# A change to a kernel

A Trainium2 kernel in raw Bass. Each change is traced through the code before it is run; then its result is given, and at the end why.

## The inputs

From the reference program:

~~~python
D_MODEL = 1024
BATCH = 1
SEQ = 512
DEPTH = 1
GRID_W = 64
CTX_LEN = 256
MIX_WIDTH = D_MODEL
POOL_WIDTH = MIX_WIDTH // 2
N_POOL_GROUPS = 4
POOL_GROUP_DIM = POOL_WIDTH // N_POOL_GROUPS
POOL_WINDOWS = (2, 4, 8, 16)
ATTN_WIDTH = MIX_WIDTH - POOL_WIDTH
N_HEADS = 8
HEAD_DIM = ATTN_WIDTH // N_HEADS
NA_KH = 8
NA_KW = 16
NA_QB = 16
NA_KB = 32
NA_NCB = GRID_W // NA_QB
D_FF = 4 * D_MODEL
N_MOD = 6
EPS = 1e-6
N_MEM = 256
MLA_HEADS = 4
QK_NOPE = 128
QK_ROPE = 64
QK_HEAD = QK_NOPE + QK_ROPE
V_HEAD = 128
Q_LORA = 384
KV_LORA = 256
ROPE_THETA = 10000.0
Q_BLOCK = 128
HG_HEADS = 4
HG_DK = 128
HG_DV = 128
HG_CHUNK = 64
MEM_HEADS = 4
MEM_HEAD_DIM = 128
MLA_WIDTH = MLA_HEADS * V_HEAD
HG_KWIDTH = HG_HEADS * HG_DK
HG_WIDTH = HG_HEADS * HG_DV
MEM_WIDTH = MEM_HEADS * MEM_HEAD_DIM
MIX_WIDTH_2 = MLA_WIDTH + HG_WIDTH + MEM_WIDTH
D_FF_2 = -(-8 * D_MODEL // (3 * 256)) * 256
IN_WIDTH = Q_LORA + KV_LORA + QK_ROPE + 2 * HG_KWIDTH + 2 * HG_WIDTH + MEM_WIDTH
def setup_inputs(seed=0):
    out = dict(first_inputs(seed))
    for name, value in second_inputs(seed + 1).items():
        if name != "x":
            out[name + "_2"] = value
    return out
def setup_inputs(seed=0):
    import zlib
    import numpy as np
    out = dict(_drawn_inputs(seed))
    spreads = {}
    factors = {'rpb': 8.0,
     'q_a_norm_2': 3.98,
     'mla_q_norm_2': 4.108,
     'mla_k_norm_2': 4.073,
     'hg_lb_logits_2': 8.0,
     'hg_out_norm_2': 4.307,
     'mem_q_norm_2': 3.57,
     'mla_out_norm_2': 3.622,
     'mem_out_norm_2': 3.83,
     'norm_ffn_2': 2.766}
    for name, (base, spread) in spreads.items():
        noise = np.random.default_rng([zlib.crc32(name.encode()), seed]).standard_normal(out[name].shape)
        drawn = base * np.exp(spread * noise) if base else spread * noise
        out[name] = __import__('jax').numpy.asarray(drawn.astype(out[name].dtype))
    for name, factor in factors.items():
        out[name] = (out[name] * factor).astype(out[name].dtype)
    return out
~~~

## The kernel

This version passes the check below. Parts that the changes do not touch are left out, as marked.

~~~python
import itertools
from collections import Counter, namedtuple
import numpy as np
import concourse.bass as bass
from concourse import mybir
F32 = mybir.dt.float32
F32R = mybir.dt.float32r
U8 = mybir.dt.uint8
I32 = mybir.dt.int32
ALU = mybir.AluOpType
ACT = mybir.ActivationFunctionType
AX = mybir.AxisListType.X
# ... lines 13 to 21 left out
    at = 0
# ... lines 23 to 105 left out
FIRST_MLP = [pair for quarter in range(4)
             for pair in [("inner", p) for p in range(max(0, 4 * quarter - 2), 4 * quarter + 2)]
             + [("outer", 4 * quarter + j) for j in range(4 if quarter < 3 else 3)]]
INNER = {i: at for at, (kind, i) in enumerate(FIRST_MLP) if kind == "inner"}
OUTER = {i: at for at, (kind, i) in enumerate(FIRST_MLP) if kind == "outer"}
G = len(FIRST_MLP)
# ... lines 112 to 120 left out
INNER_SUM = {3: 0, 4: 3, 5: 2, 6: 1}
# ... lines 122 to 141 left out
def outer_of(n):
    kind, d = FIRST_MLP[n] if 0 <= n < G else (None, None)
    return d if kind == "outer" else None
# ... lines 145 to 172 left out
def _tables():
    place, split, loads, count, final, key = {}, {}, {}, [], {}, {}
    times = Counter(b[:3] for b in PLAN if b)
    for at, b in enumerate(PLAN):
# ... lines 177 to 188 left out
    for at, b in enumerate(PLAN):
# ... lines 190 to 213 left out
def loaded(n):
    if inner_of(n) is not None:
        p = inner_of(n)
        a, b = ("w_mlp_in", 0, 4 + 2 * p), ("w_mlp_in", 1, 5 + 2 * p)
    elif outer_of(n) is not None:
        quarter, j = divmod(outer_of(n), 4)
        a, b = ("w_mlp_out", 8 * quarter, 2 * j), ("w_mlp_out", 8 * quarter + 1, 2 * j + 1)
    elif gate_of(n) is not None:
        a, b = ("w_up_2", 0, gate_of(n)), ("w_gate_2", 1, gate_of(n))
    else:
        g, j = divmod(down_of(n), 4)
        a, b = ("w_down_2", GROUPS[g][0], 2 * j), ("w_down_2", GROUPS[g][0] + 1, 2 * j + 1)
    return LOADS[PLACE[a] // CB], LOADS[PLACE[b] // CB]
# ... lines 227 to 232 left out
def reach(name, k, m, chunks=NHL):
    n, c = number(name, k, m), PLACE[name, k, m] // CB
    return sum(SPLIT_AT[i] < c + NRAW for i in range(min(n + chunks, len(SPLIT))))
class Queue:
    def __init__(self, engine):
        self.engine, self.met = engine, {}
    def wait_ge(self, sem, value):
        if value > self.met.get(sem.name, 0):
# ... lines 241 to 247 stand in the diff
    "summed root "
    "ones sel silu mod_mm mod_row mod_col mod_ab coef_a mod_acc mod_sum mod_late coef_b coef_c "
    "sq head_sq sums_hi sums_lo add_v add_g hi mult full rest_v rest_g lo "
# ... lines 251 to 253 left out
    "mix y y_sq k_mem v_mem post sq_sum "
    "mk_n relu relu_sq y_full lb_v lb_a "
    "y_part post2 add2 x_copied f_raw sig gate kk q_raw masks angle trig vt_a vt_v "
    "r0_mm r0_cp r0_px r0_v r0_ex r0_a r0_g r1_mm r1_cp r1_px r1_v r1_ex r1_a r1_g "
    "mq roots_mm roots_col gg om_n gg_n "
    "lat qp qp_sq qp_g kg k_sq kg_g rope_mm rope qn qn_sq kn kb k_n col col_sb vl_a vl_v "
    "mix2_hi mix2 part x2_s x2 x2_g x_out "
    "w12 t_w piece_hi piece_v piece_g prod p1 sums ga gu"
).split()
# ... lines 263 to 266 left out
SQ = before(x=8, c=8, xt=8, f=10, h3=8, lat=5, om=4, x2=12)
ADD_V = before(x=4, c=7, m=7, xt=1, s2=16, b=64, h3=1, half=16, x2=1, fs=44)
ADD_G = before(y=7, f=7, lat=3, om=3, x2=3)
SILU = before(c=2, q=4, gg=4, g=22)
Y = before(mix=8, half=30)
Y_SQ = before(m=8, y=8)
SQ_SUM = before(xt=2, h3=2, x2=2)
HI = before(first=16, mix=8, hm=8, h2=12, b=32, h3=16, lat=5, ml=4, form=12, fb=22)
# ... lines 275 to 280 left out
LO = before(b=32, h3=16, lat=5, ml=4, form=8)
H2_HIGH = (0, 1, 2, 4, 5, 7, 8, 10)
H2_SUMS = (3, 6, 9, 11)
# ... lines 284 to 295 stand in the diff
    return 2 * ROOTS.index(name) + 1
def summed(name):
    return SUMMED.index(name) + 1
# ... lines 299 to 319 left out
def _banks():
    of, n, order = {}, 0, range(7)
    def turn(*tiles):
        nonlocal n
        for t in tiles:
            of[t] = order[n % 7]
            n += 1
    turn(*(("w_in", m) for m in range(8)))
    for m in range(8, 12):
        turn(("w_in", m), ("ctx", m), ("pool", m - 8))
    of.update((("w_out", m), b) for m, b in enumerate((6, 0, 4, 5, 1, 2, 3, 6)))
    of.update((("w_mem_kv_2", m), b) for m, b in enumerate((0, 0, 4, 4)))
    of.update((("mem_v", i), b) for i, b in enumerate((5, 1)))
    order, n = (7, 6, 4, 0, 5, 1), 0
    of.update((("w_mlp_in", m), order[2 + m]) for m in range(4))
    of.update((("sum", 0, j), b) for j, b in enumerate((7, 6, 0, 4)))
    of.update((("sum", 1, j), b) for j, b in enumerate((7, 0, 5, 1)))
# ... lines 337 to 344 stand in the diff
    order, n = range(7), 0
    beside = [("w_in_2", m) for m in BESIDE] + [("w_uq_2", m) for m in (4, 5)] + [("rope", 2)]
    beside += [("w_uq_2", m) for m in (0, 1)] + [("rope", 0), ("w_uq_2", 2), ("rope", 1), ("w_uq_2", 3)]
    beside += [("w_ukv_2", m) for m in range(4)] + [("vl", 0), ("vl", 1), ("part", 0), ("part", 1), ("vl", 2), ("vl", 3)]
    of.update((t, 4 + i % 3) for i, t in enumerate(beside))
    of.update((("part", i), 4 + i % 2) for i in range(2, 16))
    of.update((("w_out_2", m), (2 + m) % 8) for m in range(8))
    ring = [2, 3, 4, 5, 6, 7]
    for n in range(G, LAST_PAIR + 1):
        after_odd = n > G and gate_of(n - 1) is not None and gate_of(n - 1) % 2
        for j in range(7 if n == LAST_PAIR else 4):
# ... lines 356 to 360 left out
            of["sum", n, j] = b
    return of
BANK = _banks()
KEY_BANKS = (0, 1, 6, 2)
def build(nc, xt, xn, ctxt, memt, pos, wall, vec, cst, invc, hmask, rpbw, poolw, out):
# ... lines 366 to 369 left out
    K = 1024
    base = 16512
    def at(name, offset, shape, dt=F32):
        return nc.alloc_sbuf_tensor_at(name, shape, dt, offset=base + offset)
    xT = at("xT", 0, [128, 8, 512])
# ... lines 375 to 388 left out
    lb = at("lb", t0 + 6368, [128, 4, 4])
    eps = at("eps", t0 + 6432, [128, 1])
# ... lines 391 to 400 stand in the diff
    turns_, angle = tm[0], tm[1]
    cosT = at("cosT", R + 93 * K, [128, 512])
# ... lines 403 to 415 left out
    rows_ = [at("rows", at_, [128, 2, CB * 128]) for at_ in (0, 8 * K, Q + 18176, R + 46 * K, R, R + 54 * K,
# ... lines 417 to 426 left out
    P1 = [at("P", at_, [128, 2, 512]) for at_ in (Q + 18048, Q + 22144, R + 8 * K)]
    PT1 = [at("PTs", R + 4 * K * i, [128, 2, 512]) for i in range(2)]
    kvM = at("kvM", R, [128, 4, 512])
    kM = kvM[:, 0:2, :].rearrange("p a (b t) -> p (a b) t", t=256)
    vM = kvM[:, 2:4, :]
# ... lines 432 to 440 left out
    ySL = [at("ySL", 4 * K * i, [128, 1024], F32R) for i in range(4)]
    xl = at("xl", R + 92 * K, [128, 256])
# ... lines 443 to 451 stand in the diff
    qH = at("pH", R + 88 * K, [128, 512], F32R)
    qL = at("pL", R + 90 * K, [128, 512], F32R)
# ... lines 454 to 505 left out
    banks = nc.alloc_psum_tensor("bank", [128, 8, 512], F32)
    bank = [banks[:, i, :] for i in range(8)]
# ... lines 508 to 533 left out
    def vc(name, j=0):
        p = VEC[name][0] + j
        return vecs[:, p:p + 1]
# ... lines 537 to 578 left out
    def tensor_program():
# ... lines 580 to 644 left out
        def statistic(name, parts, n=512):
# ... lines 646 to 648 left out
            mm.then_inc(s.summed, 1)
            freed[7] = s.root, logged(name)
        def statistic_of_halves(name, n=512, b=7):
            o = claim(b)
            _, high, low = HALVES[name]
            pe.wait_ge(s.sums_hi, halved(name) + 1)
            pe.wait_ge(s.sums_lo, halved(name))
            matmul(o[:, 0:n], ones_r[:, :], high, start=True, stop=False)
            matmul(o[:, 0:n], ones_r[:, :], low, start=False, stop=True).then_inc(s.summed, 1)
            freed[b] = s.root, logged(name)
# ... lines 659 to 709 left out
        def late_columns():
            pe.wait_ge(s.ident_in, 16)
# ... lines 712 to 734 left out
        mm.then_inc(s.summed, 1)
# ... lines 736 to 764 left out
        for m in range(8, 12):
# ... lines 766 to 772 left out
            pe.wait_ge(s.pool_in, 32)
# ... lines 774 to 811 left out
        def near_values(i):
# ... lines 813 to 818 left out
            if ks % 128:
                pe.wait_ge(s.vo_in, 96)
# ... lines 821 to 903 left out
        def down_form(n, i, f):
# ... lines 905 to 911 left out
            at_ = INNER_SUM[f]
            c = slice(256 * at_, 256 * at_ + 256)
            return fH[:, i, 768:1792][:, c], fSL[i][:, c], s.rest_v, REST.fs + m // 2 * 2 + at_ // 2 + 1
        def result_form(n, i, f):
# ... lines 916 to 921 left out
            at_ = INNER_SUM[f]
# ... lines 923 to 928 left out
        def product_of(n, q, pairs, first, last):
# ... lines 930 to 936 left out
            for i in pairs:
                x_h, x_l, sem, value = form_of(n, i, FORM[q])
                pe.wait_ge(sem, value)
                c = slice(128 * i, 128 * i + 128)
# ... lines 941 to 948 left out
        def first_freed(n):
            p, d = inner_of(n), outer_of(n)
            freed[BANK["sum", n, 0]] = s.sums, 5 * n + 2
            freed[BANK["sum", n, 2]] = s.sums, 5 * n + 1
            if d is not None:
                sem, value = s.y, Y.half + 2 * d
            else:
# ... lines 956 to 964 stand in the diff
                j = SUM_OF[q][0]
                if j not in claimed:
                    claim(BANK["sum", n, j])
# ... lines 968 to 970 left out
                else:
                    product_of(n, q, range(4), True, True).then_inc(s.prod, 1)
                if (n, q) in KEY_PLACE:
                    memory_statistic(KEY_PLACE[n, q])
            if first_out(n):
                for q in FIRST_ORDER:
                    mm = product_of(n, q, (3,), False, q in (2, 3, 4, 6))
                    if q not in (5, 6):
                        mm.then_inc(s.prod, 3 if q == 4 else 1)
# ... lines 980 to 988 left out
        def half_statistic(i):
# ... lines 990 to 993 left out
            matmul(o, ones[:, :], tm[3][:, 256 * i:256 * i + 256], start=False, stop=True).then_inc(s.summed, 1)
            freed[7] = s.root, logged(("post_a", "post_b")[i])
        for i in range(2):
            t = slice(256 * i, 256 * i + 256)
            for m in (6, 7):
# ... lines 999 to 1007 left out
                    if (i, m, k) == (1, 6, 28):
                        half_statistic(0)
# ... lines 1010 to 1017 stand in the diff
            return hH[:, k, :], hL[:, k, :], s.lo, LO.h3 + 8 + k + 1
        def other_half(k, i):
# ... lines 1020 to 1026 left out
        def norm_statistic(k, i):
            if (k, i) in ((3, 3), (5, 3)):
                four_sums(1, y, SQ.h3, (k - 3) // 2)
            if (k, i) == (6, 3):
                pe.wait_ge(s.add_v, ADD_V.h3 + 1)
                statistic("h3", [(tm[2][:, :], 0, 128)])
# ... lines 1033 to 1051 left out
        def recurrence(which):
            ee, aa = EE[which], AA[which]
            for n, h in enumerate((which, which + 2)):
# ... lines 1055 to 1083 left out
                pe.wait_ge(s.cst_in, 16)
# ... lines 1085 to 1117 left out
        def four_heads(name, squares, more=()):
# ... lines 1119 to 1123 left out
            mm.then_inc(s.summed, 1)
# ... lines 1125 to 1169 left out
        def dense(d):
            if d < 28:
# ... lines 1172 to 1178 left out
                if d == 9:
                    pe.wait_ge(s.head_sq, 8)
# ... lines 1181 to 1194 left out
            elif d < 34:
# ... lines 1196 to 1198 left out
                if h == 0:
                    o = claim(7)
                    pe.wait_ge(s.root, rooted("lk"))
# ... lines 1202 to 1242 left out
        def memory_item(i):
            if i < memory.n:
                h, nb = divmod(i, 4)
                pe.wait_ge(s.mq, h + 1)
                pe.wait_ge(s.mk_n, h + 1)
# ... lines 1248 to 1384 left out
    def scalar_program():
# ... lines 1386 to 1414 left out
        def root_of(name, features, dst, sums, n=512, at_=0):
            act.wait_ge(s.summed, summed(name))
            activation(dst[:, 0:n], sums[:, at_:at_ + n], ACT.Ln, bias=eps[:, 0:1], scale=1.0 / features).then_inc(s.root, 1)
            act.wait_ge(s.root, logged(name))
            activation(dst[:, 0:n], dst[:, 0:n], ACT.Exp, scale=-0.5).then_inc(s.root, 1)
        def square(dst, src, sem):
            activation(dst, src, ACT.Square).then_inc(sem, 1)
        def high_sums(name, sem, value):
            act.wait_ge(sem, value)
            copy(HALVES[name][1], HALVES[name][0], s.sums_hi)
# ... lines 1425 to 1474 left out
        nc.scalar.dma_start(cs[:, O_NA:], cst[:, O_NA:]).then_inc(s.cst_in, 16)
# ... lines 1476 to 1493 left out
        def projected(m):
# ... lines 1495 to 1497 left out
            if m < 4:
                activation(up[:, m, 8:520].rearrange("p (r c) -> p c r", c=64),
                           bank[BANK["w_in", m]].rearrange("p (c r) -> p c r", r=8), ACT.Copy).then_inc(s.u, 1)
# ... lines 1501 to 1529 left out
        def near_out(i):
            p, nb = divmod(i, 4)
            if nb == 3:
                act.wait_ge(s.weighed, 2 * i + 2)
                activation(hH[:, 4 + p, :].rearrange("p (r c) -> p c r", c=64),
                           bank[near_sum(i)].rearrange("p (c r) -> p c r", r=8), ACT.Copy).then_inc(s.hi, 1)
# ... lines 1536 to 1558 left out
        def mixer_tile(m):
# ... lines 1560 to 1562 left out
            if m == 0:
                act.wait_ge(s.summed, summed("x"))
# ... lines 1565 to 1570 left out
        act.wait_ge(s.mem_in, 16)
        for j in range(8):
            if j == 0:
                act.wait_ge(s.summed, summed("ctx"))
# ... lines 1575 to 1616 left out
        def piece_high(n, q):
            if q == 0:
                act.wait_ge(s.prod, max(0, 7 * n - (0 if starts(n) else 6)))
                if n == 0:
                    act.wait_ge(raw_in[loaded(n)[0] % NRAW], 16 * (loaded(n)[0] // NRAW + 1))
# ... lines 1622 to 1627 left out
            else:
                act.wait_ge(s.prod, 7 * (n - 1) + q + 1)
# ... lines 1630 to 1639 left out
        def first_product(n):
            act.wait_ge(s.prod, 7 * n + (1 if n == LAST_PAIR else 3))
# ... lines 1642 to 1702 left out
        def forms_free(c):
            if c == 0:
                act.wait_ge(s.rest_g, REST_G.s2 + 4)
            elif c % 4 == 0:
                act.wait_ge(s.prod, outer_done(c // 4 - 1))
# ... lines 1708 to 1718 left out
        def sums_of_form_high(c, side):
            t = slice(512 * side, 512 * side + 512)
            act.wait_ge(s.add_v, ADD_V.b + 4 * c + 3 + side)
            copy(yH[:, c % 4, 768:1792][:, t], yS[c % 4][:, t], s.full)
        def first_result(n, count):
            act.wait_ge(s.post, 16)
            act.wait_ge(s.sums, 5 * n + 3 + count)
            m = 2 * outer_of(n) + 2 - count
            copy(y[:, m, :], sum_bank(n, (1, 3)[count - 1]), s.y)
        def late_high():
# ... lines 1729 to 1744 stand in the diff
                act.wait_ge(s.add_g, ADD_G.f + i - 2)
            square((ysq[i % 2] if i else ysum)[:, :], y[:, Y_ORDER[i], :], s.sq)
        act.wait_ge(s.product, done("w_mlp_in", 7, 1))
# ... lines 1748 to 1750 left out
        act.wait_ge(s.summed, summed("pre_mlp"))
# ... lines 1752 to 1767 left out
        for n in range(G):
            p = inner_of(n - 1)
            c = 1 if n == 0 else None if p is None else p + 2
            first_sums = outer_of(n - 1) is not None and outer_of(n - 1) < 4
# ... lines 1772 to 1774 left out
                sums_of_form_high(c, 1)
                c = None
            elif p is not None:
# ... lines 1778 to 1793 stand in the diff
                first_result(n - 1, 2)
            piece_high(n + 1, 1)
            first_product(n)
            piece_high(n + 1, 2)
            if c is not None:
                sums_of_form_high(c, 0)
            if outer_of(n) == 12:
                late_high()
# ... lines 1802 to 1815 stand in the diff
            elif outer_of(n) < 4:
                first_result(n, 1)
# ... lines 1818 to 1828 left out
        activation(lb[:, 1, :], lb[:, 1, :], ACT.Exp).then_inc(s.lb_a, 1)
        activation(lb[:, 2, :], lb[:, 2, :], ACT.Exp).then_inc(s.lb_a, 1)
# ... lines 1831 to 1837 stand in the diff
            square(tm[m - 4][:, 0:256], y[:, m, 0:256], s.sq)
        root("post_a", 1024, bank[1], 256)
        act.wait_ge(s.prod, 7 * G)
        def second_norm(i, j):
            t = slice(256 * i, 256 * i + 256)
            b = bank[(0, 5)[j % 2]][:, 0:256]
            act.wait_ge(s.add2, 8 * i + j + 1)
            copy(hH[:, j, t], b, s.hi, vc("norm_mix_2", j))
            copy(xT[:, j, t], b, s.x_copied)
        def second_square(j):
            act.wait_ge(s.x_copied, 8 + j + 1)
            act.wait_ge(s.post2, 8 + j + 1)
            square(y[:, j, :], xT[:, j, :], s.sq)
# ... lines 1851 to 1906 left out
        for which in range(2):
# ... lines 1908 to 1912 left out
        def recurrence(which):
            ee, px = EE[which], PX[which]
            for n, h in enumerate((which, which + 2)):
# ... lines 1916 to 1952 left out
                if n:
                    act.wait_ge(s.summed, summed(f"hg{which}"))
# ... lines 1955 to 1962 left out
        def latent_square(m):
            act.wait_ge(s.lat, m + 1)
            act.wait_ge(s.summed, summed("mq"))
# ... lines 1966 to 1981 left out
        def dense(d):
# ... lines 1983 to 1996 left out
            if d % 2 == 0 and 2 <= d <= 8:
                m = d // 2 - 1
                act.wait_ge(s.mq, m + 1)
                if m in (0, 2):
                    act.wait_ge(s.summed, summed("h3"))
# ... lines 2002 to 2052 left out
        def memory_out(i):
# ... lines 2054 to 2059 left out
            if h == 0:
                act.wait_ge(s.summed, summed("lq"))
                square(acc[0][:, :], oM[:, 0, :], s.sq)
            else:
                if h == 1:
                    act.wait_ge(s.summed, summed("hg2"))
# ... lines 2066 to 2068 left out
        def latent_out(i):
# ... lines 2070 to 2075 left out
            if h == 0:
                act.wait_ge(s.summed, summed("om"))
                square(acc[0][:, :], o, s.sq)
            else:
                t = 2 + h % 2
                if h == 1:
                    act.wait_ge(s.summed, summed("k"))
# ... lines 2083 to 2236 left out
    def vector_program():
        dve = Queue(nc.vector)
        tt, ts, stt = nc.vector.tensor_tensor, nc.vector.tensor_scalar, nc.vector.scalar_tensor_tensor
# ... lines 2240 to 2268 left out
        def low_sums(name):
            dve.wait_ge(s.sums_hi, halved(name) + 1)
            rest(HALVES[name][2], HALVES[name][0], HALVES[name][1], s.sums_lo)
# ... lines 2272 to 2369 left out
        def window(g):
# ... lines 2371 to 2382 left out
            dve.wait_ge(s.pool_in, 32)
            tt(icn[:, g, :], src[:, 8 - lo:520 - lo], icn[:, g, :], ALU.mult).then_inc(s.pooled, 1)
            dve.wait_ge(s.pooled, n + 1)
            tt(icn[:, g, :], icn[:, g, :], up[:, g, 8:520], ALU.subtract).then_inc(s.pooled, 1)
# ... lines 2387 to 2411 left out
        def near_low(p, part):
            c = slice(32 * part, 32 * part + 32)
            dve.wait_ge(s.hi, HI.mix + MIXED[4 + p])
# ... lines 2415 to 2438 left out
        dve.wait_ge(s.root, rooted("mem"))
# ... lines 2440 to 2452 left out
        stt(out=coef[:, 3, :], in0=mod[:, 32:40, 0], scalar=1.0, in1=vcs("g_pre_mlp"), op0=ALU.add,
            op1=ALU.mult).then_inc(s.coef_b, 1)
        dve.wait_ge(s.add_g, ADD_G.y + 3)
        late_rows(8)
        dve.wait_ge(s.root, rooted("mix"))
        dve.wait_ge(s.coef_b, 2)
        dve.wait_ge(s.x_moved, 16)
        for j in range(8):
# ... lines 2461 to 2468 left out
            tt(xT[:, j, :], xT[:, j, :], o, ALU.add).then_inc(s.post, 1)
# ... lines 2470 to 2474 left out
        dve.wait_ge(s.root, rooted("pre_mlp"))
# ... lines 2476 to 2485 left out
        def tile_low(j):
# ... lines 2487 to 2489 left out
            stt(out=hL[:, j, :], in0=bank[H2_BANK[j % 3]], scalar=mod[:, 24 + j, 0:1], in1=hH[:, j, :].bitcast(F32),
                op0=ALU.add, op1=ALU.subtract).then_inc(s.rest_v, 1)
        def token_sums(i):
# ... lines 2493 to 2501 left out
            tt(s3, a[:, 0:256], a21[i % 2], ALU.subtract).then_inc(s.add_v, 1)
            dve.wait_ge(s.add_v, ADD_V.s2 + 4 * i + 1)
            stt(out=s2, in0=s1, scalar=shift_a, in1=a[:, 0:256], op0=ALU.subtract,
                op1=ALU.subtract).then_inc(s.add_v, 1)
            dve.wait_ge(s.add_v, ADD_V.s2 + 4 * i + 3)
            stt(out=s4, in0=b[:, 0:256], scalar=shift_b, in1=s2, op0=ALU.add, op1=ALU.subtract).then_inc(s.add_v, 1)
# ... lines 2508 to 2516 left out
        def weight_sums(n):
# ... lines 2518 to 2527 left out
            tt(w[1], w[0], w11, ALU.subtract).then_inc(s.t_w, 1)
# ... lines 2529 to 2531 left out
            tt(third(n)[:, 0:c], w22, w[0], ALU.subtract).then_inc(s.t_w, 1)
            dve.wait_ge(s.t_w, 4 * n + 2)
            tt(w[0], w22, w[1], ALU.subtract).then_inc(s.t_w, 1)
# ... lines 2535 to 2537 left out
            tt(fourth(n)[:, 0:c], w21, w[0], ALU.subtract).then_inc(s.t_w, 1)
# ... lines 2539 to 2542 left out
        def product_sums(n):
            u2, v = uv[n % 2][:, 0:256], uv[n % 2][:, 256:512]
            g = sum_bank(n, 1)
            dve.wait_ge(s.prod, 7 * n + 5)
# ... lines 2547 to 2554 left out
        def first_sum(n):
            u = sum_bank(n, 3)
            dve.wait_ge(s.prod, 7 * n + 7)
            tt(u, u, xu[n % 2][:, :], ALU.add).then_inc(s.sums, 1)
        weight_sums(0)
        def angles():
# ... lines 2561 to 2567 left out
            dve.wait_ge(s.mem_in, 32)
            dve.wait_ge(s.mod_sum, 4)
            dve.wait_ge(s.summed, summed("pre_mlp"))
            dve.wait_ge(s.rest_g, REST.hm + 4)
            dve.wait_ge(s.cst_in, 16)
# ... lines 2573 to 2576 left out
            ts(nn, nn, MAGIC, None, ALU.subtract).then_inc(s.angle, 1)
            yield
            for n, c in enumerate((C1, C2, C3)):
                dve.wait_ge(s.angle, 3 + n)
                stt(out=ang, in0=nn, scalar=-c, in1=ang, op0=ALU.mult, op1=ALU.add).then_inc(s.angle, 1)
# ... lines 2582 to 2598 left out
        def plain_squares():
# ... lines 2600 to 2602 left out
            stt(out=odd, in0=odd, scalar=0.0, in1=tm[0][:, :], op0=ALU.max, op1=ALU.mult).then_inc(s.mult, 1)
# ... lines 2604 to 2608 left out
        def form_sums(c):
# ... lines 2610 to 2612 left out
            dve.wait_ge(s.x_moved, 32)
# ... lines 2614 to 2618 left out
            if c % 4 == 0 and c:
                dve.wait_ge(s.prod, outer_done(c // 4 - 1))
# ... lines 2621 to 2625 left out
            tt(s2, s1, x_[:, 0:256], ALU.subtract).then_inc(s.add_v, 1)
            dve.wait_ge(s.add_v, ADD_V.b + 4 * c + 2)
            tt(s4, y_[:, 0:256], s2, ALU.subtract).then_inc(s.add_v, 1)
            tt(s3, x_[:, 0:256], late, ALU.subtract).then_inc(s.add_v, 1)
# ... lines 2630 to 2638 left out
        def added(n, count):
            m = 2 * (outer_of(n) % 4) + 2 - count
            dve.wait_ge(s.sums, 5 * n + 3 + count)
            dve.wait_ge(s.y, Y.half + 8 * (outer_of(n) // 4))
            tt(y[:, m, :], y[:, m, :], sum_bank(n, (1, 3)[count - 1]), ALU.add).then_inc(s.y, 1)
# ... lines 2644 to 2651 stand in the diff
        form_sums(0)
        odd_low(0)
        even_low(0)
        for n in range(G):
            p = inner_of(n - 1)
            c = 1 if n == 0 else None if p is None else p + 2
            added_ = outer_of(n - 1) is not None and outer_of(n - 1) >= 4
# ... lines 2659 to 2669 left out
            if c is not None:
                form_sums(c)
                odd_low(c)
# ... lines 2673 to 2685 stand in the diff
            if outer_of(n) is not None and outer_of(n) >= 4:
                added(n, 1)
            if outer_of(n) in (5, 7, 9, 10):
# ... lines 2689 to 2696 stand in the diff
        tt(lb[:, 1, :], l0, lb[:, 0, :], ALU.subtract).then_inc(s.lb_v, 1)
        tt(lb[:, 2, :], l1, lb[:, 0, :], ALU.subtract).then_inc(s.lb_v, 1)
        dve.wait_ge(s.lb_a, 2)
# ... lines 2700 to 2708 left out
        def last_tiles(i):
            t = slice(256 * i, 256 * i + 256)
# ... lines 2711 to 2717 left out
        def second_norm(i):
            t = slice(256 * i, 256 * i + 256)
            root_ = STAT[:, t] if i else bank[1][:, t]
            dve.wait_ge(s.root, rooted(("post_a", "post_b")[i]))
            for n in range(9):
                if n < 8:
                    b = bank[(0, 5)[n % 2]][:, 0:256]
                    if 8 * i + n >= 2:
                        dve.wait_ge(s.lo, LO.h3 + 8 * i + n - 1)
                    else:
                        dve.wait_ge(s.y, Y.half + 30)
                    dve.wait_ge(s.y_full, 2 + 2 * i)
# ... lines 2730 to 2736 stand in the diff
                    dve.wait_ge(s.x_copied, 8 * i + j + 1)
                    stt(out=hL[:, j, t], in0=bank[(0, 5)[j % 2]][:, 0:256], scalar=vc("norm_mix_2", j),
                        in1=hH[:, j, t].bitcast(F32), op0=ALU.mult, op1=ALU.subtract).then_inc(s.lo, 1)
# ... lines 2740 to 2748 stand in the diff
            dve.wait_ge(row_in[i], 16 * (sum(ROW_SIGNAL[q] == i for q in ROW_PLACE) + 1))
            nc.vector.tensor_copy(hm[:, 4 * i:4 * i + 4, :].rearrange("p l t -> p (l t)"),
                                  tm[i][:, :]).then_inc(s.masks, 1)
        dve.wait_ge(s.sq_sum, SQ_SUM.h3 + 2)
        nc.vector.tensor_copy(tm[2][:, :], bank[1]).then_inc(s.add_v, 1)
        dve.wait_ge(s.root, rooted("h3"))
# ... lines 2755 to 2771 left out
        def running_sums(which, n):
# ... lines 2773 to 2780 left out
            tt(px[:, 0, :], px[:, 1, :], logs_k(which, n), ALU.subtract).then_inc(r_px[which], 1)
        def recurrence(which):
            ee, aa, px, states = EE[which], AA[which], PX[which], tm[which]
            for n, h in enumerate((which, which + 2)):
                mm0, cp0, px0, v0, ex0, a0, g0 = 11 * n, 8 * n, 10 * n, 5 * n, 21 * n, 3 * n, 8 * n
                def exponents(l):
# ... lines 2787 to 2789 left out
                    if l < LEVELS - 1:
                        tt(view(e_, 0, [[2 * m, 512 // (2 * m)], [m, 2], [1, m]]),
                           view(px[:, :, :], 0, [[2 * m, 512 // (2 * m)], [512 + m, 2], [1, m]]),
                           view(px[:, :, :], 512 + m - 1, [[2 * m, 512 // (2 * m)], [0, 2], [0, m]]),
                           ALU.subtract).then_inc(r_px[which], 1)
                    else:
                        tt(run(e_, m, 0), run(px[:, 0, :], m, 0), view(px[:, 1, :], m - 1, [[2 * m, 4], [0, m]]),
                           ALU.subtract).then_inc(r_px[which], 1)
# ... lines 2798 to 2836 left out
                if n:
                    dve.wait_ge(s.summed, summed(f"hg{which}"))
# ... lines 2839 to 2861 left out
        def taken(t):
            m = BESIDE[t]
            name, n = besides(t)
            dst, sem = ((qM[:, n - 1, :], s.mq) if name == "mq" else (c32[n - 1][:, :], s.lat) if name == "lat" else
# ... lines 2866 to 2868 left out
        def latent_low(m):
# ... lines 2870 to 2872 left out
            stt(out=cL[m][:, :], in0=c32[m][:, :], scalar=g, in1=cH[m][:, :].bitcast(F32), op0=ALU.mult,
                op1=ALU.subtract).then_inc(s.lo, 1)
# ... lines 2875 to 2894 left out
        def dense(d):
# ... lines 2896 to 2916 left out
            if d in (29, 30):
                j = d - 29
                dve.wait_ge(s.product, done("w_uq_2", 2, 4 + j))
                dve.wait_ge(s.root, rooted("lq"))
# ... lines 2921 to 2927 left out
            if 35 <= d < 39:
                h = d - 35
                dve.wait_ge(s.product, done("w_ukv_2", 1, h))
                dve.wait_ge(s.root, rooted("lk"))
# ... lines 2932 to 2949 left out
            if d - 1 in PART:
# ... lines 2951 to 2954 left out
                tt(xT[:, m, :], xT[:, m, :], bank[BANK["part", i]], ALU.add).then_inc(s.part, 1)
# ... lines 2956 to 2968 left out
        def latent_item(i):
# ... lines 2970 to 2986 left out
            for h in {10: (0,), 11: (1,), 18: (2, 3)}.get(i, ()):
                dve.wait_ge(s.hi, HI.ml + h + 1)
                dve.wait_ge(s.sq, SQ.x2 + h + 1)
                stt(out=mlL[:, h, :], in0=bank[(3, 7)[h % 2]], scalar=vc("mla_out_norm_2", h),
                    in1=mlH[:, h, :].bitcast(F32), op0=ALU.mult, op1=ALU.subtract).then_inc(s.lo, 1)
# ... lines 2992 to 2997 left out
        for which in range(2):
# ... lines 2999 to 3024 left out
        def half_sums(i):
# ... lines 3026 to 3036 left out
            tt(s4, b[:, 0:256], s2, ALU.subtract).then_inc(s.add_v, 1)
# ... lines 3038 to 3059 left out
        def inner_sums(m):
# ... lines 3061 to 3065 left out
            if g:
                dve.wait_ge(s.prod, group_freed(g - 1))
# ... lines 3068 to 3071 left out
            tt(s2, s1, x1, ALU.subtract).then_inc(s.add_v, 1)
            dve.wait_ge(s.add_v, done_ + 2)
            tt(s4, y_[:, 0:256], s2, ALU.subtract).then_inc(s.add_v, 1)
            tt(s3, x1, x2, ALU.subtract).then_inc(s.add_v, 1)
        def down_odd(n):
            m, b = 2 * (down_of(n) % 4) + 1, sum_bank(n, 1)
            dve.wait_ge(s.sums, 5 * n + 4)
            tt(xT[:, m, :], xT[:, m, :], b, ALU.add).then_inc(s.x_out, 1)
        def down_even(n):
# ... lines 3081 to 3083 left out
            tt(xT[:, m, :], xT[:, m, :], b, ALU.add).then_inc(s.x_out, 1)
        def last_sums():
# ... lines 3086 to 3088 left out
            def product(q):
                dve.wait_ge(s.prod, 7 * n + LAST_ORDER.index(q) + 1)
                j, side = sum_of(n, q)
                return sum_bank(n, j)[:, late if side else early]
            def finished(m, t, q, other, count):
# ... lines 3094 to 3096 left out
                tt(xT[:, m, t], xT[:, m, t], b, ALU.add).then_inc(s.x_out, 1)
# ... lines 3098 to 3156 left out
    def gpsimd_program():
        pool = Queue(nc.gpsimd)
        tt = nc.gpsimd.tensor_tensor
        split_n = 0
        def ahead(name, k, m, chunks=NHL):
            nonlocal split_n
            while split_n < reach(name, k, m, chunks):
# ... lines 3164 to 3167 left out
                tt(wL[i % NHL][:, 0:n], raw[load(c) % NRAW][:, 0:n], wH[i % NHL][:, 0:n].bitcast(F32),
                   ALU.subtract).then_inc(s.w_lo, 1)
                split_n += 1
        def rest(low, src, high, sem):
            tt(low, src, high.bitcast(F32), ALU.subtract).then_inc(sem, 1)
# ... lines 3173 to 3196 left out
        nc.gpsimd.dma_start(pw[:, :, :], poolw).then_inc(s.pool_in, 16)
        nc.gpsimd.dma_start(icn[:, :, :], invc.partition_broadcast(128)).then_inc(s.pool_in, 16)
# ... lines 3199 to 3206 left out
        def bias(h, kinds=(0, 1, 2)):
            pool.wait_ge(bias_in[h % 2], 16 * (h // 2 + 1))
            pool.wait_ge(s.cst_in, 16)
# ... lines 3210 to 3224 left out
        for i in range(NEAR + 3):
            if i in (2, 4, 7, 11):
                g = (2, 4, 7, 11).index(i)
                pool.wait_ge(s.scaled, 2 * i)
                pool.wait_ge(s.hi, HI.mix + MIXED[g])
# ... lines 3230 to 3240 left out
            if i == NEAR:
                pool.wait_ge(s.scores, 2 * NEAR)
                nc.gpsimd.dma_start(xm[:, :, :], memt).then_inc(s.mem_in, 16)
# ... lines 3244 to 3274 left out
        def result_sum(i):
            pool.wait_ge(s.sq, SQ.f + i + 1)
            if i > 1:
                pool.wait_ge(s.add_g, ADD_G.f + i - 1)
            tt(ysum[:, :], ysum[:, :], ysq[i % 2][:, :], ALU.add).then_inc(s.add_g, 1)
# ... lines 3280 to 3290 left out
        for n in range(G):
            p = inner_of(n - 1)
            c = 1 if n == 0 else None if p is None else p + 2
            if n == INNER[2]:
                nc.gpsimd.dma_start(cosT[:, :].bitcast(I32), pos.partition_broadcast(128)).then_inc(s.mem_in, 16)
            if first_out(n):
                form_sums_rest(c, 0)
# ... lines 3298 to 3303 stand in the diff
                continue
            piece_rest(n + 1, 0)
            piece_rest(n + 1, 1)
# ... lines 3307 to 3309 left out
            if outer_of(n) == 12:
                pool.wait_ge(s.full, FULL.b + 33)
                rest(xlL[:, :, :], xlast[:, :, :], xlH[:, :, :], s.rest_g)
            if c is not None:
# ... lines 3314 to 3321 stand in the diff
        def late_squares(i):
            t = slice(256 * i, 256 * i + 256)
            pool.wait_ge(s.sq, SQ.f + 7 + 2 * i)
            pool.wait_ge(s.add_g, ADD_G.f + 5)
            tt(ysum[:, t], ysum[:, t], tm[2][:, t], ALU.add).then_inc(s.add_g, 1)
# ... lines 3327 to 3332 left out
        def keys(h):
            pool.wait_ge(s.root, rooted("h3"))
# ... lines 3335 to 3368 left out
        def dense(d):
# ... lines 3370 to 3392 left out
            if 31 <= d < 35:
# ... lines 3394 to 3396 left out
                pool.wait_ge(s.summed, summed("lk"))
# ... lines 3398 to 3401 left out
            if 36 <= d < 40:
                h = d - 36
                pool.wait_ge(s.kn, h + 1)
                pool.wait_ge(s.summed, summed("q"))
# ... lines 3406 to 3479 left out
    def sync_program():
        sp = Queue(nc.sync)
        def bias_load(h):
            if h >= 2:
                sp.wait_ge(s.bias, 3 * (h - 1))
            nc.sync.dma_start(bra[h % 2][:, :], rpbw[h]).then_inc(bias_in[h % 2], 16)
        def rows_load(*pairs):
            for p in pairs:
                q = row_ahead(p)
                if q is not None and q < FIRST:
                    sp.wait_ge(s.mod_mm, q + 1)
                elif q is not None:
                    sp.wait_ge(s.mod_acc, 2 * (q - FIRST) + 2)
# ... lines 3493 to 3495 left out
        def weights_load(i):
            if i >= NRAW:
                c = chunks[i - NRAW]
                if c in SPLIT:
                    sp.wait_ge(s.w_lo, SPLIT[c] + 1)
                else:
                    name, k, m, _ = PLAN[c * CB]
                    n = pair_of(name, k, m)
                    sp.wait_ge(s.t_w, 4 * n + (4 if k % 2 else 1))
                    sp.wait_ge(s.piece_g, low_of(n, 0) if k % 2 == 0 else max(low_of(n, 1), low_of(n, 5)))
            nc.sync.dma_start(raw[i % NRAW][:, :], wall[chunks[i]]).then_inc(raw_in[i % NRAW], 16)
        nc.sync.dma_start(xq[:, 0:4, :], xt[:, 0:4, :]).then_inc(s.xq0_in, 16)
        nc.sync.dma_start(xq[:, 4:8, :], xt[:, 4:8, :]).then_inc(s.xq1_in, 16)
# ... lines 3509 to 3513 left out
        nc.sync.dma_start(xc, ctxt).then_inc(s.ctx_in, 16)
        rows_load(4, 5)
        weights_load(3)
        weights_load(4)
# ... lines 3518 to 3524 stand in the diff
                bias_load(0)
                bias_load(1)
            if i == first_out + 2:
                bias_load(2)
                bias_load(3)
                sp.wait_ge(s.v_a, 4)
                sp.wait_ge(s.v_v, 2)
                for n in range(3):
                    for h in range(2):
                        nc.sync.dma_start(vO[64 * h:64 * h + 64, n, :],
                                          vE[64 - 64 * h:128 - 64 * h, n + h, :]).then_inc(s.vo_in, 16)
            if i == first_out + NRAW:
                for h in range(4, 8):
                    bias_load(h)
                sp.wait_ge(s.mod_acc, 24)
                nc.sync.dma_start(xT[:, :, :], xn).then_inc(s.x_moved, 16)
            if i == first_out + NRAW + NHL:
                sp.wait_ge(s.weighed, 32)
                sp.wait_ge(s.mix, 4)
                rows_load(20, 21, 22, 23)
            if i == first_f + NRAW:
                sp.wait_ge(s.rest_g, REST_G.b + 33)
# ... lines 3547 to 3556 stand in the diff
                nc.sync.dma_start(out, xT[:, :, :]).then_inc(s.x_moved, 16)
            if i in (9, 10):
# ... lines 3559 to 3563 left out
        for at_, m in enumerate((1, 0, 3, 2, 5, 4)):
            sp.wait_ge(s.x_out, 16 + at_ + 1)
            nc.sync.dma_start(out[:, m, :], xT[:, m, :]).then_inc(s.out_done, 16)
        for at_, (m, i) in enumerate(((7, 1), (6, 0), (6, 1), (7, 0))):
            t = slice(256 * i, 256 * i + 256)
            sp.wait_ge(s.x_out, 23 + at_)
            nc.sync.dma_start(out[:, m, t], xT[:, m, t]).then_inc(s.out_done, 16)
        sp.wait_ge(s.out_done, 160)
# ... lines 3572 to 3609 left out
def _arrays(i):
# ... lines 3611 to 3621 left out
    mats.update(w_in_2=w2, w_uq_2=uq, w_ukv_2=ukv)
# ... lines 3623 to 3628 left out
    mq, mk = i["mla_q_norm_2"][0], i["mla_k_norm_2"][0]
# ... lines 3630 to 3663 left out
~~~

## The check

Each version is built for the chip and then run in the instruction-level simulator with its race detector on. The run must end, and the outputs must be finite and agree with the reference within bounds. A version can fail by a data race, a semaphore race, a deadlock, NaN or inf, wrong values, a read of memory that it has not written, or a refusal by the build. The simulator fills memory that was never written with NaN and refuses most reads of bytes that still belong to an earlier tile. The race detector takes semaphore waits and drains, with what follows from them, as order. Queue order serves between TensorE's matmuls and transposes, except in the row-tile case below; on another engine it does not order a compute instruction's write after an earlier compute instruction's read, whatever the distance. It also counts as data races, when nothing orders them, two engines on one PSUM bank and 32-partition quadrant, reads included; two matmuls from different row tiles of one tiling mode into one bank and quadrant; and two Pool instructions in which different Q7 cores both read or both write the same 16 partitions, the cores being counted from each operand's start partition. A wait on an engine's compute instruction covers its earlier compute instructions. Most reads of SBUF or PSUM bytes last written under another tensor's name are refused, padding included.

## Change 1, to the kernel above

~~~diff
--- before.py
+++ after.py
@@ -241,7 +241,7 @@
             self.engine.wait_ge(sem, value)
             self.met[sem.name] = value
 SIGNALS = (
-    "raw0 raw1 raw2 raw3 vec_in xq0_in xq1_in ident_in ctx_in cst_in pool_in x_moved bias0_in bias1_in vo_in mem_in "
+    "raw0 raw1 raw2 raw3 vec_in xq0_in xq1_in ident_in ctx_in cst_in pool_in x_moved x_rest_in bias0_in bias1_in vo_in mem_in "
     "out_done "
     "rows0 rows1 rows2 rows3 "
     "w_hi w_lo product "
@@ -284,12 +284,12 @@
 NORMS = [("x", 0), ("x", 2), ("x", 4), ("ctx", 0), ("x", 6), ("ctx", 2), ("ctx", 4), ("ctx", 6)]
 def normed(which, j):
     return NORMS.index((which, j - j % 2))
-ROOTS = ("x ctx mem mix pre_mlp mk0 mk1 mk2 mk3 post_a post_b h3 mq hg0 hg1 hg2 hg3 lq lk q k "
+ROOTS = ("x ctx mem mix pre_mlp mk0 mk1 post_a post_b h3 mq hg0 hg1 hg2 hg3 lq lk q k "
          "om ol ffn").split()
 SUMMED = ROOTS
 def rooted(name):
     return 2 * ROOTS.index(name) + 2
-HALVED = "mk0 mk1 mk2 mk3 lq".split()
+HALVED = "mk0 mk1 lq".split()
 def halved(name):
     return HALVED.index(name) + 1
 def logged(name):
@@ -337,8 +337,7 @@
     for p in range(2, G):
         of.update((("sum", p, j), of["sum", p - (2 - j // 2), (1, 3, 0, 2)[j]]) for j in range(4))
     of.update({("w_mlp_out", 6): 2, ("w_mlp_out", 7): 3})
-    of.update({("mk", 0): of["sum", G - 3, 3], ("mk", 1): of["sum", G - 2, 1], ("mk", 2): of["sum", G - 2, 3],
-               ("mk", 3): of["sum", G - 2, 1]})
+    of.update({("mk", 0): of["sum", G - 2, 1], ("mk", 1): of["sum", G - 2, 3]})
     of.update({("vt", 0): 4, ("vt", 1): 6})
     of.update((("w_in_2", m), b) for m, b in zip((10, 11, 12, 13, 6, 7, 8, 9), (2, 3, 4, 6, 0, 4, 1, 2)))
     of.update({("vt", 2): 5, ("vt", 3): 6})
@@ -391,10 +390,14 @@
     small = [at("small", t0 + 6464 + 32 * i, [128, 8]) for i in range(6)]
     R = t0 + 6656
     ones_r = at("ones", t0 + 4 * O_NA, [128, 128], F32R)
-    ksq = at("ksq", R + 64 * K, [128, 256])
+    ksq = at("ksq", R + 64 * K, [128, 1024])
+    ksqL = at("ksqL", R + 64 * K, [128, 1024], F32R)
+    ksqH = at("ksqH", R + 68 * K, [128, 1024], F32R)
+    kroot = at("kroot", R + 68 * K, [128, 1024])
     def halves_of(name):
         if name[:2] == "mk":
-            return ksq[:, :], at("sumH", R + 65 * K, [128, 256], F32R)[:, :], at("sumL", R + 64 * K, [128, 256], F32R)[:, :]
+            t = slice(512 * int(name[2]), 512 * int(name[2]) + 512)
+            return ksq[:, t], ksqH[:, t], ksqL[:, t]
         return acc[0][:, :], at("sumH", R + 28 * K, [128, 512], F32R)[:, :], at("sumL", 100 * K, [128, 512], F32R)[:, :]
     HALVES = {name: halves_of(name) for name in HALVED}
     macc = [at("macc", R + (88 + 4 * i) * K, [128, 1024]) for i in range(2)]
@@ -443,9 +446,8 @@
     xlast = at("xl", 88 * K, [128, 4, 256])
     xlH = at("xlH", R + 56 * K, [128, 4, 256], F32R)
     xlL = at("xlL", R + 60 * K, [128, 4, 256], F32R)
-    ysum = at("ysum", R + 66 * K, [128, 512])
-    ysq = [at("ysq", R + (68 + 2 * i) * K, [128, 512]) for i in range(2)]
-    xr = at("xr", R + 72 * K, [128, 8, 512])
+    ysum = at("ysum", R + 72 * K, [128, 512])
+    ysq = [at("ysq", R + (74 + 2 * i) * K, [128, 512]) for i in range(2)]
     sS = [at("sS", R + (24 + 4 * i) * K, [128, 1024]) for i in range(2)]
     sH = at("sH", R + 56 * K, [128, 4, 1024], F32R)
     sL = at("sL", R + 72 * K, [128, 4, 1024], F32R)
@@ -956,9 +958,9 @@
                 sem, value = s.lo, LO.b + 2 * p + 4
             freed[BANK["sum", n, 1]] = sem, value + 1
             freed[BANK["sum", n, 3]] = sem, value + 2
-        KEY_PLACE = {(G - 2, 5): 0, (G - 1, 2): 1, (G - 1, 5): 2}
+        KEY_PLACE = {(G - 1, 4): 0, (G - 1, 6): 1}
         def memory_statistic(i):
-            statistic_of_halves(f"mk{i}", 256, BANK["mk", i])
+            statistic_of_halves(f"mk{i}", 512, BANK["mk", i])
         for n in range(G):
             claimed = set()
             for q in range(7):
@@ -1010,8 +1012,6 @@
                 if i == 0:
                     mm.then_inc(s.y_part, 1)
                 freed[b] = s.y_full, 2 * i + m - 5
-                if (i, m) == (0, 6):
-                    memory_statistic(3)
         def X3A(k):
             return hH[:, k, :], hL[:, k, :], s.lo, LO.h3 + k + 1
         def X3(k):
@@ -1729,16 +1729,13 @@
             act.wait_ge(s.relu_sq, 2 * 15)
             act.wait_ge(s.prod, 7 * (INNER[13] + 1))
             copy(xlH[:, :, :], xlast[:, :, :], s.full)
-        def memory_square(i):
-            act.wait_ge(s.k_mem, i + 1)
-            if i:
-                act.wait_ge(s.summed, summed(f"mk{i - 1}"))
-            square(ksq[:, :], kM[:, i, :], s.head_sq)
-            high_sums(f"mk{i}", s.head_sq, i + 1)
+        def memory_squares():
+            act.wait_ge(s.k_mem, 4)
+            activation(ksq[:, :], kvM[:, 0:2, :].rearrange("p a t -> p (a t)"), ACT.Square).then_inc(s.head_sq, 4)
+            act.wait_ge(s.head_sq, 4)
+            activation(ksqH[:, :], ksq[:, :], ACT.Copy).then_inc(s.sums_hi, 2)
         def memory_root(i):
-            if i:
-                act.wait_ge(s.mk_n, i)
-            root_of(f"mk{i}", 128, xl, bank[BANK["mk", i]], 256)
+            root_of(f"mk{i}", 128, kroot[:, 512 * i:512 * i + 512], bank[BANK["mk", i]])
         def result_square(i):
             act.wait_ge(s.y, Y.half + 24 + i + 1)
             if i > 2:
@@ -1778,16 +1775,11 @@
                 first_tile(n - 1)
                 even_high(c)
             if not more:
-                memory_root(0)
-                memory_square(1)
                 first_product(n)
                 ahead("w_mlp_out", OUT_ORDER[0], 6, 2)
-                memory_root(1)
-                memory_square(2)
                 result_square(2)
                 result_square(3)
-                memory_root(2)
-                memory_square(3)
+                memory_root(0)
                 continue
             piece_high(n + 1, 0)
             if first_sums:
@@ -1802,14 +1794,13 @@
             piece_high(n + 1, 3)
             if c is not None:
                 sums_of_form_high(c, 1)
-            if outer_of(n) == 13:
-                memory_square(0)
             piece_high(n + 1, 4)
             piece_high(n + 1, 5)
             piece_high(n + 1, 6)
             if outer_of(n) == 13:
                 result_square(0)
                 result_square(1)
+                memory_squares()
             if inner_of(n) is not None:
                 second_tile(n)
                 odd_high(inner_of(n) + 2)
@@ -1831,7 +1822,7 @@
         ahead("w_mlp_out", OUT_ORDER[0], 6)
         result_square(4)
         result_square(5)
-        memory_root(3)
+        memory_root(1)
         act.wait_ge(s.piece_g, 5 * G)
         for m in (6, 7):
             act.wait_ge(s.y_full, m - 5)
@@ -2644,8 +2635,8 @@
         def memory_key(i):
             dve.wait_ge(s.root, rooted(f"mk{i}"))
             dve.wait_ge(s.ones, 5)
-            stt(out=kM[:, i, :], in0=kM[:, i, :], scalar=vc("mem_k"), in1=xl[:, :], op0=ALU.mult,
-                op1=ALU.mult).then_inc(s.mk_n, 1)
+            stt(out=kvM[:, i, :], in0=kvM[:, i, :], scalar=vc("mem_k"), in1=kroot[:, 512 * i:512 * i + 512],
+                op0=ALU.mult, op1=ALU.mult).then_inc(s.mk_n, 2)
         plain_squares()
         piece_low(0, 2)
         piece_low(0, 4)
@@ -2673,13 +2664,6 @@
                 even_low(c)
             if n + 1 < G:
                 piece_low(n + 1, 2)
-            if outer_of(n) == 13:
-                low_sums("mk0")
-            if outer_of(n) == 14:
-                memory_key(0)
-                low_sums("mk1")
-                memory_key(1)
-                low_sums("mk2")
             product_sums(n)
             if n + 1 < G:
                 piece_low(n + 1, 4)
@@ -2689,8 +2673,6 @@
                 next(turn_)
         first_sum(G - 1)
         added(G - 1, 2)
-        memory_key(2)
-        low_sums("mk3")
         l0, l1 = vcs("lb0"), vcs("lb1")
         tt(lb[:, 0, :], l0, l1, ALU.max).then_inc(s.lb_v, 1)
         dve.wait_ge(s.lb_v, 1)
@@ -2730,7 +2712,8 @@
                     stt(out=b, in0=y[:, n, t], scalar=coef[:, 4, n:n + 1], in1=root_, op0=ALU.mult,
                         op1=ALU.mult).then_inc(s.post2, 1)
                     dve.wait_ge(s.post2, 8 * i + n + 1)
-                    tt(b, xr[:, n, t], b, ALU.add).then_inc(s.add2, 1)
+                    dve.wait_ge(*((s.x_moved, 48) if n < 4 else (s.x_rest_in, 16)))
+                    tt(b, xT[:, n, t], b, ALU.add).then_inc(s.add2, 1)
                 if n:
                     j = n - 1
                     dve.wait_ge(s.hi, HI.h3 + 8 * i + j + 1)
@@ -2740,9 +2723,9 @@
                 if i == 0 and n == 2:
                     last_tiles(1)
         last_tiles(0)
-        memory_key(3)
+        memory_key(0)
+        memory_key(1)
         dve.wait_ge(s.coef_c, 1)
-        dve.wait_ge(s.x_moved, 48)
         second_norm(0)
         second_norm(1)
         for i in range(2):
@@ -3298,6 +3281,9 @@
                 form_sums_rest(c, 1)
                 c = None
             if n + 1 == G:
+                result_sum(1)
+                pool.wait_ge(s.sums_hi, halved("mk1") + 1)
+                tt(ksqL[:, :], ksq[:, :], ksqH[:, :].bitcast(F32), ALU.subtract).then_inc(s.sums_lo, 2)
                 ahead("w_mlp_out", OUT_ORDER[0], 6, 2)
                 result_sum(2)
                 result_sum(3)
@@ -3314,8 +3300,6 @@
                 form_sums_rest(c, 1)
             piece_rest(n + 1, 5)
             piece_rest(n + 1, 6)
-            if outer_of(n) == 13:
-                result_sum(1)
         ahead("w_mlp_out", OUT_ORDER[0], 6)
         result_sum(4)
         result_sum(5)
@@ -3518,7 +3502,7 @@
         rows_load(6, 7)
         first_v, first_out = number("w_in", 0, 12), number("w_out", 0, 0)
         first_f = load(PLACE["w_in_2_first", 0, 14] // CB)
-        first_inner, last_inner = loaded(0)[0], loaded(G - 1)[0]
+        first_inner = loaded(0)[0]
         for i in range(5, len(LOADS)):
             if i == first_v + NRAW:
                 sp.wait_ge(s.pool_mm, 4)
@@ -3547,10 +3531,11 @@
                 for n in range(2):
                     nc.sync.dma_start(tm[n][:, :], hmask[:, 4 * n:4 * n + 4, :].rearrange("p l t -> p (l t)")
                                       ).then_inc(row_in[n], 16)
-            if i == last_inner:
-                sp.wait_ge(s.prod, 7 * (INNER[13] + 1))
+            if i == first_f + 2:
+                sp.wait_ge(s.prod, 7 * G)
                 sp.wait_ge(s.x_moved, 32)
-                nc.sync.dma_start(xr[:, :, :], out).then_inc(s.x_moved, 16)
+                nc.sync.dma_start(xT[:, 0:4, :], out[:, 0:4, :]).then_inc(s.x_moved, 16)
+                nc.sync.dma_start(xT[:, 4:8, :], out[:, 4:8, :]).then_inc(s.x_rest_in, 16)
             weights_load(i)
             if i == first_inner:
                 sp.wait_ge(s.post, 16)
~~~

### Trace

1. Hunks in order.
   - SIGNALS gains `x_rest_in`.
   - ROOTS, and so SUMMED, loses mk2 and mk3. HALVED becomes mk0, mk1, lq.
   - `_banks`: mk0 goes to `of["sum", G-2, 1]` and mk1 to `of["sum", G-2, 3]`.
   - SBUF: `ksq`/`ksqL` at R+64K (4 KiB), `ksqH`/`kroot` at R+68K (4 KiB), `ysum` at R+72K, `ysq` at R+74K and R+76K. `xr` is gone.
   - TensorE: two 512-wide statistics at (G-1,4) and (G-1,6). The one at (0,6) is gone.
   - ScalarE: `memory_squares` once, after `result_square(1)`. `memory_root(0)` ends the last trip, and `memory_root(1)` comes after the loop.
   - VectorE: two `memory_key` calls before `second_norm`, which now adds `xT` instead of `xr`.
   - GpSimd: `result_sum(1)` moves to the last trip, and the low halves are formed there.
   - Sync: the stash is reloaded into `xT` at `first_f + 2`, in two DMAs.

2. Trip numbers. FIRST_MLP has 14 inner and 15 outer items, so G = 29. INNER[13] = 25, and outer 12, 13, 14 are n = 26, 27, 28.

3. Banks, by the printed recurrence: sum 0 = (7,6,0,4), 1 = (7,0,5,1), 2 = (6,4,7,5), 3 = (0,1,6,7), 4 = (4,5,0,6), 5 = (1,7,4,0), 6 = (5,6,1,4), 7 = (7,0,5,1), 8 = (6,4,7,5). The period is 6. Sum 27 equals sum 3, so mk0 sits in bank 1 and mk1 in bank 7. Sum 28 equals sum 4, banks 4, 5, 0, 6, so neither statistic touches a bank of the running item.

4. Are banks 1 and 7 free? `first_freed(27)` with d = 13 gives bank 1 `s.y >= Y.half+27` and bank 7 `Y.half+28`. `added(27,1)` on VectorE is the 27th half increment and reads `sum_bank(27,1)`. `added(27,2)` is the 28th and reads `sum_bank(27,3)`. Those are the last readers, and `claim` takes these waits.

5. Release of those banks. Afterwards `freed[b] = s.root, logged(name)`. Bank 1 is later written by ScalarE in `root("post_a", 1024, bank[1], 256)`. Its own earlier read, the Ln, is covered because `root_of` waits `s.root >= logged(name)` before the Exp. Bank 7 goes to the half statistic. The line that claims it is left out, but `freed[7]` names the mk1 root, just as it named the mk2 root before: sum 27 index 3 was mk2's bank.

6. Semaphore totals.
   - `head_sq`: four increments of 1 become one of 4, so `head_sq, 8` at d == 9 still holds.
   - `sums_hi`: `halved+1` implies one earlier increment. The new +2 brings 3, which is what mk1 asks, and lq asks 4.
   - `sums_lo`: GpSimd adds 2. mk0 asks 1, mk1 asks 2, lq asks 3.
   - Can VectorE's lq increment meet an mk wait? VectorE has already waited for `rooted("mk1")`, which follows the TensorE statistic that waited for 2. It cannot.
   - `mk_n`: +2 per key call. `kvM[:, 0]` holds heads 0 and 1, so `h + 1` is right for h = 0..3.
   - Root and summed order: mk0, mk1, post_a on both ScalarE and TensorE, matching ROOTS.

7. Is there a cycle around n = 28?
   - TensorE after (28,4) needs the ksq halves. ScalarE makes the high ones at the end of trip 27, after `piece_high(28,6)`, which asks `prod` 7·27+7 = 196, and after `result_square(1)`, which asks `Y.half+26`. Neither depends on n = 28.
   - GpSimd at n = 28 runs `result_sum(1)` (`SQ.f+2`), then waits `sums_hi` 3 and subtracts, before `ahead`. So `ahead`'s need for ScalarE work does not stand in front of the statistic.
   - ScalarE's `first_product(28)` asks 7·28+3, reached before q = 4. `result_square(2)` asks `Y.half+27`. `result_square(3)` asks 28 and `ADD_G.f+1`, which `result_sum(1)` gives.
   - VectorE's `product_sums(28)` asks 7·28+5, incremented by the q = 4 product ahead of the statistic. No cycle appears.

8. SBUF R+64K to R+78K. `sH` (R+56K to 72K) and `sL` (R+72K to 88K) are read by the inner products. ScalarE is the first writer of `ksq`, `ksqH`, `ysum` and `ysq`. Its `late_high` at n = 26 waited `prod >= 7 * (INNER[13] + 1)` = 182, which covers those reads. `xlL` ends at R+64K, so it does not overlap.

9. Name changes. GpSimd reads `ksq` and writes `ksqL` at the same elements in one elementwise instruction. TensorE then reads `ksqL`, last written under that name. `kroot[:, 0:512]` overwrites the first half of `ksqH`. GpSimd's read is covered by `sums_lo`, and TensorE's read of that half by `summed("mk0")`. The mk1 matmul reads the other half, whose bytes are rewritten only after `summed("mk1")`. VectorE reads `kroot` after the full root count.

10. The riskiest place is the reload into `xT`, bytes 0 to 16K. `ySL[i]` at 4K·i covers exactly these bytes and holds low halves for outer products. SP waits `s.prod >= 7 * G`, after which every item's product is finished. Does another scratch tile still live there, such as the `xu` read by `first_sum(28)` after that count? All four `ySL` slots serve the last outer products, so likely nothing written earlier can survive in those bytes.

11. Do the closing w_mlp_out matmuls for m = 6, 7 still read `ySL`? Their operands are left out. The separate `xlH`/`xlL` copy of a plain quarter suggests that they use plain pieces, not sums. Also, the earlier version let ScalarE write `xT` after `y_full` 2, with half 1 possibly still running. That points the same way.

12. Order of the reload itself. It waits `x_moved` 32, so the stash to `out` has landed. The Trainium skill's DMA page says only the full count of 16 per DMA means landed, and two in-flight DMAs should not share a semaphore. Here the halves use `x_moved` (to 48) and `x_rest_in` (16). VectorE waits the first for n < 4 and the second for n ≥ 4, which matches the `0:4` and `4:8` slices. ScalarE's `copy(xT[:, j, t], ...)` waits `add2 >= 8i+j+1`, incremented by the very add that reads that slice.

13. Can SP block early at `first_f + 2`? w_in_2 is consumed after `second_norm`, and the raw ring is refilled in load order, so the loads of the MLP stand before `first_f`. Reaching 7·G needs none of the loads behind the wait.

14. Operand legality: the GpSimd subtract is SBUF only. The VectorE add takes one PSUM input and one SBUF input. The matmuls are 512 wide, one bank. ScalarE squares a contiguous 1024. Removed waits: the VectorE and ScalarE ones tied to mk2 and mk3 served buffers now gone (`xl`, the single `ksq`). Whether a hidden line still names `xr` or `last_inner` cannot be seen. The next writers of R+68K after `kroot` are not printed either.

15. Weighing: no printed line gives a failure. The riskiest access is the DMA into `xT` over `ySL`, closed by `sp.wait_ge(s.prod, 7 * G)`. The second is `kroot` over `ksqH`, closed by `summed`. The forecast is a pass, with the remaining doubt on unseen aliases.

Verdict before the run: it passes the check (chance of passing: 80 in 100).

### Result

The version passed the check.

## Why change 1 passed

A near version failed with a semaphore race:

~~~text
SemaphoreRace: DVE (I-15061) waits for semaphore $111 s_x_moved >= 48, which can be met by SP (I-572) (incremented it to 48) and also by SP (I-573) (incremented it to 64): on hardware the wait may pass after either.
~~~

From that version to this one:

~~~diff
--- before.py
+++ after.py
@@ -242,5 +242,5 @@
             self.met[sem.name] = value
 SIGNALS = (
-    "raw0 raw1 raw2 raw3 vec_in xq0_in xq1_in ident_in ctx_in cst_in pool_in x_moved bias0_in bias1_in vo_in mem_in "
+    "raw0 raw1 raw2 raw3 vec_in xq0_in xq1_in ident_in ctx_in cst_in pool_in x_moved x_rest_in bias0_in bias1_in vo_in mem_in "
     "out_done "
     "rows0 rows1 rows2 rows3 "
@@ -2713,5 +2713,5 @@
                         op1=ALU.mult).then_inc(s.post2, 1)
                     dve.wait_ge(s.post2, 8 * i + n + 1)
-                    dve.wait_ge(s.x_moved, 48 if n < 4 else 64)
+                    dve.wait_ge(*((s.x_moved, 48) if n < 4 else (s.x_rest_in, 16)))
                     tt(b, xT[:, n, t], b, ALU.add).then_inc(s.add2, 1)
                 if n:
@@ -3535,6 +3535,6 @@
                 sp.wait_ge(s.prod, 7 * G)
                 sp.wait_ge(s.x_moved, 32)
-                for at_ in (0, 4):
-                    nc.sync.dma_start(xT[:, at_:at_ + 4, :], out[:, at_:at_ + 4, :]).then_inc(s.x_moved, 16)
+                nc.sync.dma_start(xT[:, 0:4, :], out[:, 0:4, :]).then_inc(s.x_moved, 16)
+                nc.sync.dma_start(xT[:, 4:8, :], out[:, 4:8, :]).then_inc(s.x_rest_in, 16)
             weights_load(i)
             if i == first_inner:
~~~

The place most easily broken is the reload of the stash into `xT` by two DMAs in flight together. Each half now counts on its own semaphore: `xT[:, 0:4, :]` raises `s.x_moved` from 32 to 48, and `xT[:, 4:8, :]` raises `s.x_rest_in` to 16. VectorE waits with `dve.wait_ge(*((s.x_moved, 48) if n < 4 else (s.x_rest_in, 16)))`, so each wait has one DMA that can meet it.

The near version put both on `s.x_moved`, with waits of 48 and 64. Its message says the wait for 48 "can be met by SP (I-572) (incremented it to 48) and also by SP (I-573)". That rule comes from the message. The skill's DMA page gives the chip's reason: engines of one DMA finish independently, and with two DMAs on one semaphore the later one's early completions can fill the earlier one's count. The values 48 and 64 looked ordered only because the code issues the DMAs in that order.

The overwrite of `ySL` is held by `sp.wait_ge(s.prod, 7 * G)`, and the source by `sp.wait_ge(s.x_moved, 32)`. The run ended cleanly in the simulator; no run on a chip is shown.

The trace in hindsight. The forecast was right. Step 12 decided it: it matched the two semaphores to slices `0:4` and `4:8` and named the shared-semaphore hazard that the near version shows.

Step 14 is false in "served buffers now gone (`xl`, the single `ksq`)": `xl = at("xl", R + 92 * K, [128, 256])` still stands, and `ksq` grew to [128, 1024]. Its "tied to mk2 and mk3" is also too narrow: at i = 1 the removed code waited `summed("mk0")` and `mk_n` 1.

Step 10's "nothing written earlier can survive" rested on unprinted placements, step 11 on left-out operands, step 13 on the left-out load order. The pass settles these, and step 14's unseen names, for the simulator only. Recounted, the banks 1 and 7, G = 29, 182 and 196 hold.

To carry over. When one DMA is split into two that may be in flight together and a consumer waits for each part separately, check that each part has its own semaphore; rising thresholds on a shared one do not tell which DMA landed.
